# A change to a kernel

A Trainium2 kernel in Tile. Each change is traced through the code before it is run; then its result is given, and at the end why.

## The inputs

From the reference program:

~~~python
D_MODEL = 1024
BATCH = 1
SEQ = 512
DEPTH = 2
GRID_W = 64
CTX_LEN = 256
N_MIXERS = 2
GLA_HEADS = 4
GLA_DK = D_MODEL // 2
GLA_DV = D_MODEL
GLA_DK_HEAD = GLA_DK // GLA_HEADS
GLA_DV_HEAD = GLA_DV // GLA_HEADS
GLA_LOW_RANK = 16
GLA_GATE_NORM = 16.0
GLA_CHUNK = 64
ROPE_BASE = 10000.0
NA_HEADS = 16
NA_HEAD_DIM = D_MODEL // NA_HEADS
NA_KH = 8
NA_KW = 16
D_FF = 2816
CONV_W = 3
EPS = 1e-6
BLOCK = 128
MLA_HEADS = 8
MLA_NOPE = 64
MLA_ROPE = 32
MLA_V = 64
MLA_Q_RANK = 384
MLA_KV_RANK = 256
SB_HEADS = 8
SB_DIM = 64
RET_HEADS = 8
RET_DK = 64
RET_DV = 64
BRANCH_WIDTH = 512
N_BRANCH = 3
D_FF_2 = 4 * D_MODEL
IN_SIZES = (MLA_Q_RANK, MLA_KV_RANK, MLA_ROPE,
            SB_HEADS * SB_DIM, SB_HEADS * SB_DIM, SB_HEADS * SB_DIM,
            RET_HEADS * RET_DK, RET_HEADS * RET_DK, RET_HEADS * RET_DV, RET_HEADS * RET_DV,
            N_BRANCH * D_MODEL)
D_IN = sum(IN_SIZES)
_drawn_inputs = setup_inputs
def setup_inputs(seed=0):
    out = dict(first_inputs(seed))
    for name, value in second_inputs(seed + 1).items():
        if name != "x":
            out[name + "_2"] = value
    return out
def setup_inputs(seed=0):
    import zlib
    import numpy as np
    out = dict(_drawn_inputs(seed))
    spreads = {}
    factors = {'norm1_g': 4.853,
     'norm2_g': 4.669,
     'ffn_conv_b': 7.171,
     'gla_a_b': 4.37,
     'gla_norm_g': 8.0,
     'na_rpb': 8.0,
     'norm_mix_g_2': 2.799,
     'mla_q_norm_g_2': 8.0,
     'mla_kv_norm_g_2': 8.0,
     'ret_norm_g_2': 6.805,
     'final_norm_g_2': 8.12,
     'norm_mlp_g_2': 5.118}
    for name, (base, spread) in spreads.items():
        noise = np.random.default_rng([zlib.crc32(name.encode()), seed]).standard_normal(out[name].shape)
        drawn = base * np.exp(spread * noise) if base else spread * noise
        out[name] = __import__('jax').numpy.asarray(drawn.astype(out[name].dtype))
    for name, factor in factors.items():
        out[name] = (out[name] * factor).astype(out[name].dtype)
    return out
~~~

## The kernel

This version passes the check below. Parts that the changes do not touch are left out, as marked.

~~~python
from contextlib import ExitStack
import numpy as np
import concourse.bass as bass
import concourse.tile as tile
from concourse import mybir
F32 = mybir.dt.float32
F32R = mybir.dt.float32r
U32 = mybir.dt.uint32
I32 = mybir.dt.int32
AF = mybir.ActivationFunctionType
ALU = mybir.AluOpType
AX = mybir.AxisListType
PSUM = bass.MemoryType.PSUM
P = 128
NL = 512
NC = 256
NT = NL + NC
KD = 8
EPS = 1e-6
NEG = -1.0e30
VEC = {}
# ... lines 22 to 37 left out
        ("ident", P), ("ones", P), ("invr", 1), ("invm", 1), ("sgr", 1), ("sgm", 1), ("pio2", 1),
        ("uf", P), ("ub", P), ("ident2", P),
        ("mask_sb", P), ("blk64", P), ("tri_sb", P), ("neg_sb", P), ("neg_mla", P), ("nones", P),
    ):
        CON[name] = (off, n)
        off += n
    return off
NCON = _con_layout()
NCON0 = CON["uf"][0]
SEGS = (8, 7, 7)
T2 = 16
TA = 11
TH = 10
NAF = (1.24, 0.58)
FILL = (0.9, 1.8, 1.2)
AW = 4
AEV = 2.5
GF = (0.95, 1.2)
LEVELS = (64, 32, 16, 8, 4, 2, 1)
def _constants():
    i = np.arange(P)
    row, col = i[:, None], i[None, :]
    c = np.zeros((P, NCON), np.float32)
    def put(name, a):
        o, n = CON[name]
        c[:, o:o + n] = a
    put("ident", np.eye(P))
# ... lines 65 to 89 left out
    sg = np.where((i // 32) % 2 == 0, -1.0, 1.0)[:, None]
    rope = np.stack([np.cos(ang.astype(np.float64)), sg * np.sin(ang.astype(np.float64))], 1)
# ... lines 92 to 122 left out
def _lay_out(inp):
# ... lines 124 to 126 left out
    out["cT"] = np.ascontiguousarray(g["ctx"][0].reshape(NC, KD, P).transpose(2, 1, 0))
    c2 = np.stack([g["c"][0], g["c_ctx"]], 0)
    out["c2"] = np.ascontiguousarray(c2.reshape(2, KD, P).transpose(2, 1, 0)).reshape(P, 16)
    aw, ab = [], []
    for l in range(2):
        w = g["ada_w"][l].reshape(KD, P, 6, KD, 4, 32)
        b = g["ada_b"][l].reshape(6, KD, P)
        for va, vb in ((1, 0), (2, 3), (4, 5)):
# ... lines 135 to 138 left out
            else:
                aw.append(s.transpose(0, 1, 4, 2, 3, 5).reshape(KD, P, 2048))
            ab.append(np.concatenate([b[va], b[vb]], 0).T)
    out["ada_w"] = np.ascontiguousarray(np.stack(aw, 0))
# ... lines 143 to 166 left out
    out["gla_wo"] = _wt(g["gla_w_out"][0], 8, P)
    for l in range(2):
        out[f"ffn_in{l}"] = _wt(g["ffn_w_in"][l], 8, P)
        wo = g["ffn_w_out"][l]
        c0 = 0
        for s, n in enumerate(SEGS):
            out[f"ffn_out{l}{s}"] = _wt(wo[c0 * P:(c0 + n) * P], n, P)
# ... lines 174 to 176 left out
    out["na_wo"] = _wt(g["na_w_out"][0], 8, P)
# ... lines 178 to 199 left out
def weave(main, filler, scale=1.0):
    debt = 0.0
    for w in main:
        debt += w * scale
        while debt > 0:
            c = next(filler, None)
            if c is None:
                debt = 0.0
                break
            debt -= c
def mixed(main, side, every):
    t = 0.0
    for w in main:
        yield w
        t += w
        if t >= every:
            t -= every
            c = next(side, None)
            if c is not None:
                yield c
def drain(gen):
    for _ in gen:
        pass
class Net:
    def __init__(self, tc, io):
# ... lines 225 to 231 stand in the diff
        return self.ps.tile([P, 1024], F32, tag="s2", bufs=2, name="s2")
    def mm(self):
        return self.ps.tile([P, 512], F32, tag="mm", bufs=self.nmm, name="mm")
    def con(self, name):
        o, n = CON[name]
        if o >= NCON0:
            b, t = self.cst2
            return t[:, o - b:o - b + n]
        return self.cst[:, o:o + n]
    def load_con(self, pool, first, last, queue=None):
# ... lines 242 to 245 left out
    def vec(self, name, j, n=1):
        o, _ = VEC[name]
# ... lines 248 to 252 left out
    def exp_ln(self, after=None):
# ... lines 254 to 262 left out
    def prefetch(self, *srcs):
        self.ready = [self.weight(s, s.shape[-1]) for s in srcs]
    def weight(self, src, n):
        nc = self.nc
        if self.ready:
            return self.ready.pop(0)
        st = self.W.tile([P, 1024], F32, tag="wst", bufs=2, name="wst")
        nc.sync.dma_start(out=st[:, :n], in_=src)
        hi = self.W.tile([P, 1024], F32R, tag="whi", bufs=3, name="whi")
        lo = self.W.tile([P, 1024], F32R, tag="wlo", bufs=3, name="wlo")
        nc.scalar.activation(out=hi[:, :n], in_=st[:, :n], func=AF.Copy)
        nc.vector.tensor_tensor(out=lo[:, :n], in0=st[:, :n], in1=hi[:, :n].bitcast(F32), op=ALU.subtract)
        return hi, lo
    def split(self, hi, lo, src):
        self.nc.scalar.activation(out=hi, in_=src, func=AF.Copy)
        self.nc.vector.tensor_tensor(out=lo, in0=src, in1=hi.bitcast(F32), op=ALU.subtract)
    def mm3(self, outs, whi, wlo, xs, first, last):
        nc = self.nc
        for o, (xh, xl) in zip(outs, xs):
            nc.tensor.matmul(o, whi, xh, start=first, stop=False)
        for o, (xh, xl) in zip(outs, xs):
            nc.tensor.matmul(o, whi, xl, start=False, stop=False)
        for o, (xh, xl) in zip(outs, xs):
            nc.tensor.matmul(o, wlo, xh, start=False, stop=last)
    def setup(self, ctx):
        tc, nc, io = self.tc, self.nc, self.io
        ent = ctx.enter_context
        self.C = ent(tc.tile_pool(name="const", bufs=1))
        self.W = ent(tc.tile_pool(name="wts", bufs=1))
# ... lines 292 to 295 left out
    def rstd(self, out, acc, n, feats, ps=None):
        nc = self.nc
        for o in range(0, n, 512):
            e = min(n, o + 512)
            z = self.mm()[:, :e - o] if ps is None else ps[:, o:e]
# ... lines 301 to 303 left out
    def gada(self, sg, pool, tags, lag=0):
        nc, io = self.nc, self.io
        ps = self.ps.tile([P, 512], F32, tag="ad", bufs=1, name="ad")
        steps = [(kc, half) for kc in range(KD) for half in range(2)]
        st = []
        for i in range(len(steps) + lag):
            if i < len(steps):
                kc, half = steps[i]
                t = self.sb(pool, [P, 1024], *tags[i % len(tags)])
                nc.sync.dma_start(out=t, in_=io["ada_w"][sg - 1, kc, :, half * 1024:(half + 1) * 1024])
                st.append(t)
            if i >= lag:
                kc, half = steps[i - lag]
                for gg in range(2):
                    g = 2 * half + gg
                    nc.tensor.matmul(ps[32 * g:32 * g + 32, :], self.scT[:, kc, :],
# ... lines 320 to 323 left out
        nc.vector.transpose(out=t[:, :512], in_=ps)
        m = self.C.tile([P, 16, 2], F32, name=f"mod{sg}")
        b = self.vec("ada_b", 16 * sg, 16).unsqueeze(2).to_broadcast([P, 16, 2])
        nc.vector.tensor_tensor(out=m, in0=t[:, :512].rearrange("p (j r) -> p j r", r=32)[:, :, 0:2], in1=b, op=ALU.add)
        self.mod[sg] = m
    def ada0(self, pool, tags):
        nc, io = self.nc, self.io
        ps = self.ps.tile([P, 512], F32, tag="ad", bufs=1, name="ad")
# ... lines 332 to 340 left out
        m = self.mod[0] = self.C.tile([P, 16, 2], F32, name="mod0")
        gs = self.C.tile([P, 8, 2], F32, name="gs0")
        yield gs
        for q in range(4):
            for kc in range(KD):
                for g in range(4):
                    o = (kc % 2) * 512 + g * P
                    nc.tensor.matmul(ps[32 * g:32 * g + 32, q * P:q * P + P], self.scT[:, kc, :],
                                     st[4 * q + kc // 2][:, o:o + P], start=(kc == 0), stop=(kc == KD - 1),
                                     skip_group_check=True)
            t = self.sb(pool, [P, NT], "gl", 2)[:, :P]
            nc.vector.transpose(out=t, in_=ps[:, q * P:q * P + P])
# ... lines 353 to 357 left out
            nc.vector.scalar_tensor_tensor(out=gs[:, J], in0=m[:, J], scalar=1.0,
# ... lines 359 to 363 left out
    def gains(self, sg, half, gname, l):
        nc = self.nc
        gs = self.C.tile([P, 8, 2], F32, name=f"gs{sg}")
        g = self.vec(gname, 8 * l, 8).unsqueeze(2).to_broadcast([P, 8, 2])
        nc.vector.scalar_tensor_tensor(out=gs, in0=self.mod[sg][:, 8 * half:8 * half + 8, :], scalar=1.0, in1=g,
                                       op0=ALU.add, op1=ALU.mult)
        return gs
    def sumsq(self, pool, x, k, parts, tags):
        nc = self.nc
        lo, hi = min(p[0] for p in parts), max(p[1] for p in parts)
        acc = self.sb(pool, [P, hi], *tags["acc"])
        for j in range(k):
            sq = self.sb(pool, [P, hi], *tags["sq"]) if j else acc
            for p in parts:
# ... lines 378 to 381 left out
    def token_rstd(self, pool, x, parts, tags, ps=None):
        lo, hi = min(p[0] for p in parts), max(p[1] for p in parts)
        self.exp_ln()
        acc = self.sumsq(pool, x, KD, parts, tags)
        rs = self.sb(tags.get("keep", pool), [P, hi], *tags["rs"])
        self.rstd(rs[:, lo:hi], acc[:, lo:hi], hi - lo, 1024, ps)
        return rs
    def modulate(self, pool, x, gs, sh, shoff, hh, hl, parts, tags, perm=False, rs=None):
        nc = self.nc
        hi = max(p[1] for p in parts)
        if rs is None:
            rs = self.token_rstd(pool, x, parts, tags)
        for j in range(KD):
            t = self.sb(pool, [P, hi], *tags["sq"])
            for a, b, r in parts:
                nc.vector.scalar_tensor_tensor(out=t[:, a:b], in0=x[:, j, a:b], scalar=gs[:, j, r:r + 1], in1=rs[:, a:b],
                                               op0=ALU.mult, op1=ALU.mult)
            for a, b, r in parts:
                bias = sh[:, shoff + j, r:r + 1]
                u, h, l = t[:, a:b], hh[:, j, a:b], hl[:, j, a:b]
                if perm and a == NC:
                    u = u.rearrange("p (r b c) -> p b r c", r=8, b=4)
                    h, l = (z.rearrange("p (b r c) -> p b r c", b=4, r=8) for z in (h, l))
                    nc.scalar.activation(out=h, in_=u, func=AF.Identity, bias=bias)
                    nc.scalar.activation(out=t[:, a:b], in_=t[:, a:b], func=AF.Identity, bias=bias)
                    nc.vector.tensor_tensor(out=l, in0=u, in1=h.bitcast(F32), op=ALU.subtract)
                else:
                    nc.scalar.activation(out=h, in_=u, func=AF.Identity, bias=bias)
                    nc.vector.scalar_tensor_tensor(out=l, in0=u, scalar=bias, in1=h.bitcast(F32), op0=ALU.add,
                                                   op1=ALU.subtract)
    def modulate0(self, pool, x, gs, sh, shoff, hh, hl, parts, tag, js):
        nc = self.nc
        for j in js:
            u = self.sb(pool, [P, NT], *tag)
            for a, b, r in parts:
                sc, bi = gs[:, j, r:r + 1], sh[:, shoff + j, r:r + 1]
                nc.scalar.activation(out=hh[:, j, a:b], in_=x[:, j, a:b], func=AF.Identity, scale=sc, bias=bi)
                nc.gpsimd.tensor_scalar(out=u[:, a:b], in0=x[:, j, a:b], scalar1=sc, scalar2=bi, op0=ALU.mult,
                                        op1=ALU.add)
            lo, hi = min(p[0] for p in parts), max(p[1] for p in parts)
            nc.vector.tensor_tensor(out=hl[:, j, lo:hi], in0=u[:, lo:hi], in1=hh[:, j, lo:hi].bitcast(F32),
                                    op=ALU.subtract)
    def start(self, x):
        nc, io = self.nc, self.io
        c2 = self.C.tile([P, KD, 2], F32, name="c2")
        nc.sync.dma_start(out=c2, in_=io["c2"].rearrange("p (k r) -> p k r", r=2))
        nc.gpsimd.dma_start(out=self.cst, in_=io["con"][:, :NCON0])
        nc.gpsimd.dma_start(out=self.vecs, in_=io["vecs"])
        for j in range(0, KD, 2):
            nc.sync.dma_start(out=x.t[j // 2][:, :, NC:NT], in_=io["xT"][:, j:j + 2, :])
            nc.scalar.dma_start(out=x.t[j // 2][:, :, 0:NC], in_=io["cT"][:, j:j + 2, :])
        self.scT = self.C.tile([P, KD, 32], F32, name="scT")
# ... lines 434 to 439 stand in the diff
        next(ada0)
        w3 = [self.weight(io["gla_a1"][0, 0], 512), self.weight(io["gla_qkr"][0, 0], 1024)]
        gs0 = next(ada0)
        w3.append(self.weight(io["gla_qkr"][4, 0], 1024))
        xs = [[(hh[:, k, NC:NT], hl[:, k, NC:NT]), (hh[:, k, 0:NC], hl[:, k, 0:NC])] for k in range(KD)]
        u = pool.tile([64, NT], F32, name="u")
        nc.vector.memset(u, 1.0)
        accs = [(self.mm(), self.mm())] + [(t[:, :512], t[:, 512:]) for t in (self.s2(), self.s2())]
        def first(js):
            for k in js:
                for i, ((pl, pc), (whi, wlo)) in enumerate(zip(accs, w3)):
                    m = P if i else 64
                    self.mm3([pl[:m, :], pc[:m, :NC]], whi[:, m * k:m * k + m], wlo[:, m * k:m * k + m], xs[k],
                             k == 0, k == KD - 1)
        for q in range(5):
            if q < 4:
                next(ada0)
                for j in range(2 * q, 2 * q + 2):
                    nc.vector.tensor_tensor(out=x[:, j, :], in0=x[:, j, :], in1=rs, op=ALU.mult)
                self.modulate0(pool, x, gs0, self.mod[0], 8, hh, hl, [(0, NC, 1), (NC, NT, 0)], ("E", 3),
# ... lines 460 to 470 left out
        for d in range(2):
            nc.scalar.activation(out=u[32 * d:32 * d + 16, NC:NT], in_=pl[32 * d:32 * d + 16, :], func=AF.Copy)
            nc.scalar.activation(out=u[32 * d:32 * d + 16, 0:NC], in_=pc[32 * d:32 * d + 16, :NC], func=AF.Copy)
        self.tap("u", u)
        def proj(piece):
            whi, wlo = self.weight(io["gla_qkr"][piece, 0], 1024)
            pl, pc = self.mm(), self.mm()
            for k in range(KD):
                self.mm3([pl, pc[:, :NC]], whi[:, P * k:P * k + P], wlo[:, P * k:P * k + P], xs[k], k == 0, k == KD - 1)
                if k < KD - 1:
                    yield 0.98
            return pl, pc
# ... lines 483 to 485 left out
        def qk_proj(h):
            qk = QK[h] = self.sb(pool, [P, 2, NT], "qk", 2)
            raw = self.sb(pool, [P, 2, NL], "rw", 2)
            for i, sc in ((0, P ** -0.5), (1, 1.0)):
                pl, pc = accs[1 + i] if h == 0 else (yield from proj(h + 4 * i))
                nc.scalar.activation(out=raw[:, i, :], in_=pl, func=AF.Copy, scale=sc)
                nc.scalar.activation(out=qk[:, i, 0:NC], in_=pc[:, :NC], func=AF.Copy, scale=sc)
                yield 0.98
            sw = self.sb(pool, [P, 2, NL], "rw", 2)
            for b in range(4):
                s = b ^ 1
                nc.scalar.dma_start(out=sw[32 * b:32 * b + 32], in_=raw[32 * s:32 * s + 32])
            cs = rope[:, 0:1, :].to_broadcast([P, 2, NL])
            sn = rope[:, 1:2, :].to_broadcast([P, 2, NL])
            nc.vector.tensor_tensor(out=qk[:, :, NC:NT], in0=raw, in1=cs, op=ALU.mult)
            nc.gpsimd.tensor_tensor(out=sw, in0=sw, in1=sn, op=ALU.mult)
            nc.vector.tensor_tensor(out=qk[:, :, NC:NT], in0=qk[:, :, NC:NT], in1=sw, op=ALU.add)
            self.tap(f"qk{h}", qk)
        def v_proj(h):
            v = V[h] = self.sb(pool, [P, 6, 256], "v", 1)
            w2 = [self.weight(io["gla_v"][h, i], 1024) for i in range(2)]
            for n2 in range(3):
                pv = self.mm()
                for m in range(2):
                    n = 2 * n2 + m
                    for k in range(KD):
                        whi, wlo = w2[k // 4]
                        ws = slice(256 * (k % 4), 256 * (k % 4) + 256)
                        o = pv[:, 256 * m:256 * m + 256]
                        xh, xl = hh[:, k, n * P:n * P + P], hl[:, k, n * P:n * P + P]
                        nc.tensor.matmul(o, xh, whi[:, ws], start=(k == 0), stop=False)
                        nc.tensor.matmul(o, xh, wlo[:, ws], start=False, stop=False)
                        nc.tensor.matmul(o, xl, whi[:, ws], start=False, stop=(k == KD - 1))
# ... lines 519 to 525 left out
        def r_proj(h):
            sr = SR[h] = self.sb(pool, [P, 2, NT], "sr", 1)
            for i in range(2):
                pl, pc = yield from proj(8 + 2 * h + i)
                self.act(out=sr[:, i, NC:NT], in_=pl, func=AF.Silu)
                self.act(out=sr[:, i, 0:NC], in_=pc[:, :NC], func=AF.Silu)
                yield 0.98
            self.exp_ln()
        def gates(h, B):
            bc = B["bc"] = self.sb(pool, [P, 2, NT], "bc", 1)
            ls = []
            for d in range(2):
                z = self.s2()
# ... lines 539 to 541 left out
                l = self.sb(pool, [P, NT], "gl", 2)
# ... lines 543 to 556 left out
        def level_e(ln, bc, qk):
# ... lines 558 to 560 left out
            def half(t, s):
# ... lines 562 to 568 left out
            nc.vector.tensor_tensor(out=half(E[:, 1, :], 0), in0=bm, in1=half(b, 0), op=ALU.subtract)
            nc.vector.tensor_tensor(out=half(E[:, 1, :], 1), in0=cm, in1=half(c, 1), op=ALU.subtract)
# ... lines 571 to 573 left out
        def decays(d, B, qk):
            f = self.sb(pool, [P, 2, NT], "F", 2)
            bd = B["bc"][:, d, :]
# ... lines 577 to 584 left out
            B["F", d], B["dec", d] = f, dec
        def intra(h, B):
            yield from gates(h, B)
            qk, bc = QK[h], B["bc"]
            A = B["A"] = self.sb(pool, [P, 6, P], "A", 1)
            ap_ = self.s2()
# ... lines 591 to 593 left out
            nc.vector.tensor_tensor(out=A, in0=chunks(ap_[:, :NT]),
# ... lines 595 to 597 left out
            for ln in range(len(LEVELS)):
                if ln + 1 < len(LEVELS):
                    Es.append(level_e(ln + 1, bc, qk))
                if ln in (3, 5):
                    decays((ln - 3) // 2, B, qk)
                E = Es[ln]
                lp = self.s2()
# ... lines 605 to 607 left out
                nc.vector.copy_predicated(A, lev[:, ln:ln + 1, :].bitcast(U32).to_broadcast([P, 6, P]),
                                          chunks(lp[:, :NT]))
                yield 3.0
            self.tap(f"A{h}", A)
        def inter(h, B):
            qk, A, v, sr = QK[h], B["A"], V[h], SR[h]
            S, kts = [], []
            for d in range(2):
                tp = self.s2()
                for n in range(6):
                    nc.tensor.transpose(tp[:, n * P:n * P + P], B["F", d][:, 1, n * P:n * P + P], self.con("ident"))
                kt = self.sb(pool, [P, NT], "gl", 2)
                nc.scalar.activation(out=kt, in_=tp[:, :NT], func=AF.Copy)
                kts.append(kt)
                yield 1.0
            for d in range(2):
                order = (0, 1, 2, 3, 4, 5) if d == 0 else (1, 0, 5, 4, 3, 2)
                states = {order[0]: None}
                for i, n in enumerate(order[:5]):
                    if i % 4 == 0:
                        dp = self.s2()
# ... lines 629 to 633 left out
                    else:
                        nc.vector.scalar_tensor_tensor(out=s, in0=states[n], scalar=B["dec", d][:, n:n + 1], in1=o,
# ... lines 636 to 639 left out
            y = B["y"] = self.sb(pool, [P, 2, NT], "y", 1)
            for n0, cnt in ((0, 4), (4, 2)):
                op = self.s2()
                w = cnt * P
                t0 = n0 * P
                for dv in range(2):
                    for m in range(cnt):
                        n = n0 + m
                        o = op[:, 512 * dv + m * P:512 * dv + m * P + P]
                        terms = [(v[:, n, P * dv:P * dv + P], A[:, n, :])]
                        for d in range(2):
                            if S[d][n] is not None:
                                terms.append((S[d][n][:, P * dv:P * dv + P], B["F", d][:, 0, n * P:n * P + P]))
# ... lines 653 to 655 left out
                yh = y[:, :, t0:t0 + w]
                ov = op.rearrange("p (e t) -> p e t", e=2)[:, :, :w]
                nc.vector.tensor_copy(yh, ov)
                sq = self.sb(pool, [P, 2, NT], "E", 3)
                nc.scalar.activation(out=sq[:, :, :w], in_=yh, func=AF.Square)
                nc.vector.tensor_tensor(out=sq[:, 0, :w], in0=sq[:, 0, :w], in1=sq[:, 1, :w], op=ALU.add)
                yield 3.0
                rs = self.sb(pool, [P, NT], "gl", 2)
                self.rstd(rs, sq[:, 0, :w], w, 256, self.s2())
                nc.vector.tensor_tensor(out=yh, in0=yh, in1=rs[:, :w].unsqueeze(1).to_broadcast([P, 2, w]), op=ALU.mult)
                for dv in range(2):
                    nc.vector.scalar_tensor_tensor(out=yh[:, dv, :], in0=yh[:, dv, :], scalar=self.vec("gla_norm_g", dv),
                                                   in1=sr[:, dv, t0:t0 + w], op0=ALU.mult, op1=ALU.mult)
        def ada():
            for sg in range(1, 6):
                yield from self.gada(sg, pool, (("aw", AW),), AW - 1)
# ... lines 672 to 677 stand in the diff
            B = {}
# ... lines 679 to 707 stand in the diff
                    pv = o.rearrange("p (b r c) -> p r b c", b=4, r=8)
                    xv, xo = (t.rearrange("p (r b c) -> p r b c", r=8, b=4) for t in (x[:, n, a:b], perm[:, n, :]))
                    for b4 in range(4):
                        nc.vector.scalar_tensor_tensor(out=xo[:, :, b4], in0=pv[:, :, b4], scalar=gsc, in1=xv[:, :, b4],
                                                       op0=ALU.mult, op1=ALU.add)
# ... lines 713 to 718 stand in the diff
        mod = self.mod[sg]
        def proj(piece):
            outs = [self.mm() for _ in parts]
            whi, wlo = self.weight(io[f"ffn_in{l}"][piece, 0], 1024)
            for k in range(KD):
                self.mm3([o[:, :b - a] for o, (a, b, r) in zip(outs, parts)], whi[:, P * k:P * k + P],
                         wlo[:, P * k:P * k + P], [(hh[:, k, a:b], hl[:, k, a:b]) for a, b, r in parts],
                         k == 0, k == KD - 1)
            return outs
        c0 = 0
        for s, cnt in enumerate(SEGS):
            hid = []
            for n in range(c0, c0 + cnt):
                cv = self.sb(pool, [P, hi], *tcv)
                w0, w1, w2 = (self.vec("conv_w", 66 * l + 22 * i + n) for i in range(3))
                for o, (a, b, r) in zip(proj(n), parts):
# ... lines 735 to 741 left out
                for o, (a, b, r) in zip(proj(22 + n), parts):
                    nc.vector.tensor_tensor(out=cv[:, a:b], in0=o[:, :b - a], in1=cv[:, a:b], op=ALU.mult)
                yh = self.sb(pool, [P, hi], *tyh, F32R)
                yl = self.sb(pool, [P, hi], *tyl, F32R)
                self.split(yh[:, lo:hi], yl[:, lo:hi], cv[:, lo:hi])
                hid.append((yh, yl))
            c0 += cnt
            self.block1_out(f"ffn_out{l}{s}", cnt, lambda k: hid[k][0], lambda k: hid[k][1], x, sg, 1, parts)
    def na(self, hh, hl, yh, yl, pool):
        nc, io = self.nc, self.io
        msk = pool.tile([P, 7, P], F32, name="namask")
        nc.scalar.dma_start(out=msk, in_=io["namask"].rearrange("p (n q) -> p n q", q=P))
        LAT, CTX = slice(NC, NT), slice(0, NC)
        KR = ((0, 2), (0, 3), (1, 4), (2, 4))
        BO = (0, 2, 2, 5)
        lat = [(hh[:, j, LAT], hl[:, j, LAT]) for j in range(KD)]
        ctx = [(hh[:, j, CTX], hl[:, j, CTX]) for j in range(KD)]
        qs, ks, vs, live = {}, {}, {}, {}
        def proj(p):
            q = qs[p] = [self.sb(pool, [P, NL], "q", 4, F32R) for _ in range(2)]
            k = ks[p] = [self.sb(pool, [P, NT], "k", 4, F32R) for _ in range(2)] + [self.sb(pool, [P, NT], "kl", 2, F32R)]
            half = (slice(0, 64), slice(64, 128))
            def keys(o, cols):
                for e, R in enumerate(half):
                    nc.scalar.activation(out=k[e][R, cols], in_=o[R], func=AF.Copy)
                for e, R in enumerate(half):
                    nc.vector.tensor_tensor(out=k[2][R, cols], in0=o[R], in1=k[e][R, cols].bitcast(F32), op=ALU.subtract)
            o = yield from self.gproj(io["na_qk"][p, 0], lat, KD)
            for e, R in enumerate(half):
                nc.scalar.activation(out=q[e][R], in_=o[R], func=AF.Copy, scale=0.125)
            for e, R in enumerate(half):
                nc.vector.scalar_tensor_tensor(out=q[e][half[1 - e]], in0=o[R], scalar=0.125, in1=q[e][R].bitcast(F32),
                                               op0=ALU.mult, op1=ALU.subtract)
            yield 0.65
            w = self.weight(io["na_qk"][8 + p, 0], 1024)
            o = yield from self.gproj(None, lat, KD, w=w)
            keys(o, LAT)
            yield 0.65
            o = yield from self.gproj(None, ctx, KD, w=w, n=NC)
            keys(o, CTX)
            for e, R in enumerate(half):
                nc.vector.tensor_copy(k[e][half[1 - e]], k[e][R].bitcast(F32))
            yield 0.33
            if p % 2 == 0:
                v = vs[p // 2] = self.sb(pool, [P, 6, 256], "v", 2)
                w2 = [self.weight(io["na_v"][p // 2, i], 1024) for i in range(2)]
                for n2 in range(3):
                    pv = self.mm()
                    for m in range(2):
                        n = 2 * n2 + m
                        o = pv[:, 256 * m:256 * m + 256]
                        for j in range(KD):
                            wh, wl = w2[j // 4]
                            ws = slice(256 * (j % 4), 256 * (j % 4) + 256)
                            xh, xl = hh[:, j, n * P:n * P + P], hl[:, j, n * P:n * P + P]
                            nc.tensor.matmul(o, xh, wh[:, ws], start=(j == 0), stop=False)
                            nc.tensor.matmul(o, xh, wl[:, ws], start=False, stop=False)
                            nc.tensor.matmul(o, xl, wh[:, ws], start=False, stop=(j == KD - 1))
                            if j < KD - 1:
                                yield 0.33
                        if m:
                            nc.scalar.activation(out=v[:, 2 * n2:2 * n2 + 2, :], func=AF.Copy,
                                                 in_=pv.rearrange("p (m e) -> p m e", m=2))
                        yield 0.33
# ... lines 806 to 819 left out
        def scores(h, b):
# ... lines 821 to 823 left out
            q, k, kl, bm = qs[p][e], ks[p][e], ks[p][2], live["bm"]
# ... lines 825 to 828 left out
            s = self.ps.tile([P, 512], F32, tag="sl", bufs=2, name="sl")
            c = sc[:, 256 * (b % 2):256 * (b % 2) + 256]
            for o, cols in ((s[:, :w], slice(NC + k0 * P, NC + k1 * P)), (c, CTX)):
# ... lines 832 to 841 left out
            pt = self.sb(pool, [P, 640], "P", 3)
            self.act(out=pt[:, :w], in_=S[:, :w], func=AF.Exp, bias=m[:, 0:1], accum_out=m[:, 2:3])
            self.act(out=pt[:, w:w + NC], in_=c, func=AF.Exp, bias=m[:, 0:1], accum_out=m[:, 3:4])
            nc.vector.tensor_tensor(out=m[:, 2:3], in0=m[:, 2:3], in1=m[:, 3:4], op=ALU.add)
            nc.vector.reciprocal(out=m[:, 2:3], in_=m[:, 2:3])
            nc.vector.tensor_scalar(out=pt[:, :w + NC], in0=pt[:, :w + NC], scalar1=m[:, 2:3], scalar2=None, op0=ALU.mult)
            live[h, b] = pt
        def trans(h, b):
            pt = live.pop((h, b))
            n = KR[b][1] - KR[b][0] + 2
            tp = self.ps.tile([P, 1024], F32, tag="tp", bufs=1, name="tp")
# ... lines 853 to 860 left out
        def mix(h, b):
            p, e = h // 2, h % 2
            if e == 0 and b == 0:
                live["po"] = self.ps.tile([P, 512], F32, tag="po", bufs=1, name="po")
# ... lines 865 to 870 left out
            if e == 1 and b == 3:
                self.split(yh[:, p, :], yl[:, p, :], po)
        def attend(h0):
            steps = [(h, b) for h in range(2 * h0, 2 * h0 + 2) for b in range(4)]
            for st in steps:
                live["q"].append(st)
                scores(*st)
                yield 1.0
                if len(live["q"]) > 2:
                    trans(*live["q"][-3])
                    yield 1.0
                if len(live["q"]) > 3:
                    mix(*live["q"][-4])
                    yield 1.0
# ... lines 885 to 896 stand in the diff
        mix(*q[-2])
        mix(*q[-1])
    def tables(self, keep, pool):
        nc, io = self.nc, self.io
        pos = self.sb(pool, [P, NL], "ta", TA, I32)
        nc.scalar.dma_start(out=pos, in_=io["pos"].to_broadcast([P, NL]))
        pf = self.sb(pool, [P, NL], "ta", TA)
        nc.vector.tensor_copy(pf, pos)
        magic = 12582912.0
        c1 = 6.28125
# ... lines 907 to 909 left out
        for name in ("r", "m"):
# ... lines 911 to 924 left out
            nc.vector.tensor_scalar(out=sn, in0=sn, scalar1=self.con("sg" + name), scalar2=None, op0=ALU.mult)
# ... lines 926 to 942 left out
    def refine(self, r, ps, feats, tmp):
# ... lines 944 to 946 left out
        nc.scalar.activation(out=v, in_=ps[:, :n], func=AF.Identity, scale=1.0 / feats, bias=self.eps)
# ... lines 948 to 950 left out
    def ma(self):
        return self.ps.tile([P, NL], F32, tag="ma", bufs=4, name="ma")
    def colsum(self, acc, tok=False):
        nc = self.nc
        ps = self.ma()
        if tok:
            for n in range(4):
                nc.tensor.matmul(ps[:, n:n + 1], acc[:, n * P:n * P + P], self.con("ones")[:, 0:1], start=True, stop=True)
            return ps[:, 0:4]
        nc.tensor.matmul(ps, self.con("ones"), acc, start=True, stop=True)
        return ps
    def rs(self, out, ps, feats, tmp):
        self.act(out=out, in_=ps, func=AF.Ln, scale=1.0 / feats, bias=self.eps)
        self.act(out=out, in_=out, func=AF.Exp, scale=-0.5)
        self.refine(out, ps, feats, tmp)
    def norm2(self, pool, x, g, xh, xl, first, proj, pre=None, toks=(False,)):
        nc = self.nc
        ta = lambda: self.sb(pool, [P, NL], "ta", TA)
        self.prefetch(*first)
        accs = [ta() for _ in range(1 + (pre is not None))]
        self.exp_ln()
        for j in range(KD):
# ... lines 973 to 975 left out
            for acc, sc in zip(accs, (1.0, None if pre is None else pre[:, j:j + 1])):
# ... lines 977 to 980 left out
        out = [[proj(0)]]
        for tok in toks:
            n = 4 if tok else NL
            r = self.sb(pool, [P, n], "rst", 1) if tok else self.sb(self.X, [P, n], "rsb", 1)
            if pre is None:
                self.rs(r, self.colsum(accs[0], tok), 1024, ta)
            else:
                r1, r2 = ta()[:, :n], ta()[:, :n]
                self.rs(r1, self.colsum(accs[0], tok), 1024, ta)
                nc.vector.tensor_tensor(out=r, in0=r1, in1=r1, op=ALU.mult)
                nc.vector.tensor_tensor(out=r, in0=r, in1=self.colsum(accs[1], tok), op=ALU.mult)
                self.rs(r2, r, 1024, ta)
# ... lines 993 to 1001 left out
    def gproj(self, src, xs, kc, col0=0, stride=P, m=P, w=None, n=NL):
        whi, wlo = w or self.weight(src, kc * stride)
# ... lines 1004 to 1017 left out
    def mix(self, l, x, xd, xh, xl, pool):
        nc, io = self.nc, self.io
# ... lines 1020 to 1026 left out
        def proj(piece):
            return self.fproj(io[f"w_in{l}"][piece, 0], xs, KD)
# ... lines 1029 to 1062 left out
        def scaled(out, ps, sc=None):
# ... lines 1064 to 1068 left out
        sb = []
# ... lines 1070 to 1153 left out
        half = (slice(0, 64), slice(64, 128))
# ... lines 1155 to 1181 left out
        def mla_scores(h, b):
# ... lines 1183 to 1193 left out
            B = slice(b * P, b * P + P)
# ... lines 1195 to 1247 left out
        fill = fill_a()
        weave(mla(), fill, FILL[0])
        drain(fill)
# ... lines 1251 to 1377 left out
        def ret_av(h, s):
# ... lines 1379 to 1383 left out
            if e == 1 and s == 3:
# ... lines 1385 to 1388 left out
                rs = ta()
                self.act(out=rs, in_=vp, func=AF.Ln, bias=self.eps)
                self.act(out=rs, in_=rs, func=AF.Exp, scale=-0.5)
                nc.vector.tensor_tensor(out=rs, in0=yp, in1=rs, op=ALU.mult)
# ... lines 1393 to 1395 left out
                nc.vector.scalar_tensor_tensor(out=rs, in0=rs, scalar=self.vec("ret_norm_g", 4 * l + p), in1=g,
                                               op0=ALU.mult, op1=ALU.mult)
                yc.append(out_pair(rs))
# ... lines 1399 to 1408 left out
        fill = fill_b()
        weave(stick(), fill, FILL[1])
        drain(fill)
        fill = fill_c(1, yb)
        weave(retention(), fill, FILL[2])
        drain(fill)
# ... lines 1415 to 1428 left out
    def mlp(self, l, x, xh, xl, pool):
        nc, io = self.nc, self.io
        xs = [(xh[:, k, :], xl[:, k, :]) for k in range(KD)]
        def proj(n):
            return self.fproj(io[f"w_up{l}"][n, 0], xs, KD)
        ahead, rsb = self.norm2(pool, x, self.vec("norm_mlp_g", 8 * l, 8), xh, xl,
                                [io[f"w_up{l}"][i, 0] for i in (0, 1)], proj)
        for s in range(4):
            hid = []
            for n in range(8):
                o = ahead.pop(0) if ahead else proj(8 * s + n)
                t = self.sb(pool, [P, NL], "tf", 4)
                nc.vector.scalar_tensor_tensor(out=t, in0=o, scalar=0.0, in1=rsb, op0=ALU.max, op1=ALU.mult)
                yh = self.sb(pool, [P, NL], "ty", 10, F32R)
                yl = self.sb(pool, [P, NL], "ta", TA, F32R)
                nc.gpsimd.tensor_tensor(out=t, in0=t, in1=t, op=ALU.mult)
                self.split(yh, yl, t)
                hid.append((yh, yl))
# ... lines 1447 to 1454 left out
class _Tokens:
    def __init__(self, ctx, lat):
        self.ctx, self.lat = ctx, lat
    def __getitem__(self, key):
        p, j, t = key
        if t.start >= NC:
            return self.lat[p, j, t.start - NC:t.stop - NC]
        return self.ctx[p, j, t]
def emit(tc, io):
    nc = tc.nc
    net = Net(tc, io)
    with ExitStack() as top:
        net.setup(top)
        LATP, CTXP = (NC, NT, 0), (0, NC, 1)
        with ExitStack() as b1:
            pool = lambda n: tc.tile_pool(name=n, bufs=1)
# ... lines 1471 to 1479 stand in the diff
                x = _Chunks([net.sb(G, [P, 2, NT], *t) for t in (("F", 2), ("F", 2), ("y", 1), ("sr", 1))])
                net.start(x)
                rs = net.token_rstd(G, x, [(0, NT)], dict(acc=("A", 1), rs=("bc", 1), sq=("gl", 2)))
                net.gla(x, rs, hh, hl, yd, G)
            X = top.enter_context(tc.tile_pool(name="x2", bufs=1, side="right"))
            net.X = X
            x2 = X.tile([P, KD, NL], F32, name="x2")
            for j in range(0, KD, 2):
                nc.scalar.dma_start(out=x2[:, j:j + 2, :], in_=io["xT"][:, j:j + 2, :])
            with ExitStack() as f:
                XC = f.enter_context(pool("XC"))
                xc = XC.tile([P, KD, NC], F32, name="xc")
                for j in range(0, KD, 2):
# ... lines 1493 to 1505 stand in the diff
                net.modulate(F, x, gs, net.mod[3], 8, hh, hl, [CTXP, LATP], tags, perm=True)
            with ExitStack() as f:
                N = f.enter_context(pool("N"))
                NY = f.enter_context(tc.tile_pool(name="NY", bufs=1, side="right"))
                yh = NY.tile([P, KD, NL], F32R, name="nyh")
                yl = NY.tile([P, KD, NL], F32R, name="nyl")
# ... lines 1512 to 1519 stand in the diff
        with ExitStack() as b2:
            net.nmm = 3
            net.ps = b2.enter_context(tc.tile_pool(name="psum2", bufs=1, space=PSUM))
            H = b2.enter_context(tc.tile_pool(name="H2", bufs=1))
            xh = H.tile([P, KD, NL], F32R, name="xh")
            xl = H.tile([P, KD, NL], F32R, name="xl")
            TB = b2.enter_context(tc.tile_pool(name="TB", bufs=1))
            DR = b2.enter_context(tc.tile_pool(name="spill", bufs=1, space=bass.MemoryType.DRAM))
            xd = DR.tile([P, KD, NL], F32, name="xd")
            G = b2.enter_context(tc.tile_pool(name="G2", bufs=1))
            gs = net.gains(5, 0, "norm2_g", 1)
            parts = [(0, NL, 0)]
            net.modulate(G, x2, gs, net.mod[4], 8, xh, xl, parts, dict(sq=("ta", TA)), rs=rs)
            net.ffn(1, x2, xh, xl, 5, G, parts, ("tf", 4), ("ty", 10), ("ta", TA))
            net.tables(TB, G)
            for l in range(2):
                net.mix(l, x2, xd, xh, xl, G)
                net.mlp(l, x2, xh, xl, G)
            net.exp_ln()
            ta = lambda: net.sb(G, [P, NL], "ta", TA)
# ... lines 1540 to 1545 left out
            rs = ta()
            net.rs(rs, net.colsum(acc), 1024, ta)
            for j in range(KD):
                o = ta()
                nc.vector.scalar_tensor_tensor(out=o, in0=x2[:, j, :], scalar=net.vec("final_norm_g", j), in1=rs,
# ... lines 1551 to 1557 left out
    io = {}
    for name, a in arrays.items():
        io[name] = nc.dram_tensor(name, a.shape, mybir.dt.from_np(a.dtype), kind="ExternalInput").ap()
# ... lines 1561 to 1566 left out
~~~

## The check

Each version is built for the chip and then run in the instruction-level simulator with its race detector on. The run must end, and the outputs must be finite and agree with the reference within bounds. A version can fail by a data race, a semaphore race, a deadlock, NaN or inf, wrong values, a read of memory that it has not written, or a refusal by the build. The simulator fills memory that was never written with NaN and refuses most reads of bytes that still belong to an earlier tile. Tile gives a tile its slot at its first write; tiles of one tag take their slots in the order in which the code first writes them, while other ready work may be reordered; a deadlock over slots is found when the kernel is built.

## Change 1, to the kernel above

~~~diff
--- before.py
+++ after.py
@@ -225,7 +225,7 @@
         self.tc, self.nc, self.io = tc, tc.nc, io
         self.tap = lambda name, ap: None
         self.pre = self.other = None
-        self.ready = []
+        self.ready, self.begun = [], {}
     def sb(self, pool, shape, tag, bufs=1, dt=F32):
         return pool.tile(list(shape), dt, tag=tag, bufs=bufs, name=tag)
     def s2(self):
@@ -434,6 +434,11 @@
         nc.vector.memset(self.scT, 0.0)
         self.act(out=self.scT[:, :, 0:2], in_=c2, func=AF.Silu)
         self.mod = {}
+    def gla_alloc(self, n):
+        if n % 4 >= 2:
+            t = self.s2()
+            return [t[:, :512], t[:, 512:]]
+        return [self.mm(), self.ps.tile([P, 512], F32, tag="ad", bufs=1, name="ad") if n % 2 else self.mm()]
     def gla(self, x, rs, hh, hl, yd, pool):
         nc, io = self.nc, self.io
         ada0 = self.ada0(pool, [("aw", AW)] * AW + [("qk", 2)] * 2 + [("v", 1)] + [("rw", 2)] * 2)
@@ -672,6 +677,13 @@
         def seq(*g):
             for x in g:
                 yield from x
+        def reload():
+            for k in range(6):
+                t = self.sb(pool, [P, 1024], "aw", AW)
+                nc.sync.dma_start(out=t[:, :NT], in_=yd[:, k, :])
+                self.split(hh[:, k, :], hl[:, k, :], t[:, :NT])
+                yield 0.6
+        wo = lambda k: hh[:, k, :], lambda k: hl[:, k, :], [(NC, NT, 0), (0, NC, 1)]
         side = ada()
         drain(qk_proj(0))
         for h in range(4):
@@ -679,29 +691,37 @@
             fill = mixed(seq(v_proj(h), r_proj(h)), side, AEV)
             weave(intra(h, B), fill, GF[0])
             drain(fill)
-            fill = mixed(qk_proj(h + 1), side, AEV) if h < 3 else side
+            fill = mixed(qk_proj(h + 1), side, AEV) if h < 3 else seq(side, reload(), self.out_ahead(
+                "gla_wo", KD, *wo, 6, self.gla_alloc))
             weave(inter(h, B), fill, GF[1])
             drain(fill)
             if h < 3:
                 nc.gpsimd.dma_start(out=yd[:, 2 * h:2 * h + 2, :], in_=B["y"])
-        y = B["y"]
-        for h in range(3):
-            for dv in range(2):
-                k = 2 * h + dv
-                t = self.sb(pool, [P, 1024], "aw", AW)
-                nc.sync.dma_start(out=t[:, :NT], in_=yd[:, k, :])
-                self.split(hh[:, k, :], hl[:, k, :], t[:, :NT])
         for dv in range(2):
-            self.split(hh[:, 6 + dv, :], hl[:, 6 + dv, :], y[:, dv, :])
-    def block1_out(self, wname, K, hh, hl, x, sg, half, parts, perm=None):
-        nc, io = self.nc, self.io
+            self.split(hh[:, 6 + dv, :], hl[:, 6 + dv, :], B["y"][:, dv, :])
+    def out_step(self, wname, K, hh, hl, parts, n, ks, alloc=None):
+        if n not in self.begun:
+            outs = alloc(n) if alloc else [self.mm() for _ in parts]
+            self.begun[n] = outs, self.weight(self.io[wname][n, 0], K * P)
+        outs, (whi, wlo) = self.begun[n]
+        for k in ks:
+            self.mm3([o[:, :b - a] for o, (a, b, r) in zip(outs, parts)], whi[:, P * k:P * k + P], wlo[:, P * k:P * k + P],
+                     [(hh(k)[:, a:b], hl(k)[:, a:b]) for a, b, r in parts], k == 0, k == K - 1)
+        return outs
+    def out_ahead(self, wname, K, hh, hl, parts, cut, alloc=None):
+        for n in range(2):
+            self.out_step(wname, K, hh, hl, parts, n, (), alloc)
+        for k in range(cut):
+            for n in range(2):
+                self.out_step(wname, K, hh, hl, parts, n, (k,))
+                yield sum(0.65 * (b - a) / NL for a, b, r in parts)
+        self.cut = cut
+    def block1_out(self, wname, K, hh, hl, x, sg, half, parts, perm=None, alloc=None):
+        nc = self.nc
         gate = self.mod[sg]
+        begun = len(self.begun)
         for n in range(KD):
-            outs = [self.mm() for _ in parts]
-            whi, wlo = self.weight(io[wname][n, 0], K * P)
-            for k in range(K):
-                self.mm3([o[:, :b - a] for o, (a, b, r) in zip(outs, parts)], whi[:, P * k:P * k + P],
-                         wlo[:, P * k:P * k + P], [(hh(k)[:, a:b], hl(k)[:, a:b]) for a, b, r in parts], k == 0, k == K - 1)
+            outs = self.out_step(wname, K, hh, hl, parts, n, range(self.cut if n < begun else 0, K), alloc)
             for o, (a, b, r) in zip(outs, parts):
                 gsc = gate[:, 8 * half + n, r:r + 1]
                 if perm is not None:
@@ -713,6 +733,7 @@
                 else:
                     nc.vector.scalar_tensor_tensor(out=x[:, n, a:b], in0=o[:, :b - a], scalar=gsc, in1=x[:, n, a:b],
                                                    op0=ALU.mult, op1=ALU.add)
+        self.begun = {}
     def ffn(self, l, x, hh, hl, sg, pool, parts, tcv, tyh, tyl):
         nc, io = self.nc, self.io
         lo, hi = min(p[0] for p in parts), max(p[1] for p in parts)
@@ -885,12 +906,12 @@
         sc = self.ps.tile([P, 512], F32, tag="sc", bufs=1, name="sc")
         live["q"] = []
         drain(proj(0))
+        wo = lambda k: yh[:, k], lambda k: yl[:, k], [(0, NL, 0)]
         for p in range(8):
-            fill = proj(p + 1) if p < 7 else iter(())
+            fill = proj(p + 1) if p < 7 else self.out_ahead("na_wo", KD, *wo, 7)
             weave(attend(p), fill, NAF[(p + 1) % 2])
             drain(fill)
         q = live["q"]
-        self.prefetch(*(io["na_wo"][i, 0] for i in (0, 1)))
         trans(*q[-2])
         mix(*q[-3])
         trans(*q[-1])
@@ -1471,9 +1492,10 @@
             H = b1.enter_context(pool("H"))
             hh = H.tile([P, KD, NT], F32R, name="hh")
             hl = H.tile([P, KD, NT], F32R, name="hl")
+            ps1 = ExitStack()
+            net.nmm = 3
+            net.ps = ps1.enter_context(tc.tile_pool(name="psum1", bufs=1, space=PSUM))
             with ExitStack() as g:
-                net.nmm = 3
-                net.ps = g.enter_context(tc.tile_pool(name="psum1", bufs=1, space=PSUM))
                 G = g.enter_context(pool("G"))
                 DR = g.enter_context(tc.tile_pool(name="yspill", bufs=1, space=bass.MemoryType.DRAM))
                 yd = DR.tile([P, KD, NT], F32, name="yd")
@@ -1493,13 +1515,16 @@
                     nc.scalar.dma_start(out=xc[:, j:j + 2, :], in_=io["cT"][:, j:j + 2, :])
                 x = _Tokens(xc, x2)
                 F = f.enter_context(pool("F0"))
-                net.nmm = 8
-                net.ps = f.enter_context(tc.tile_pool(name="psum1", bufs=1, space=PSUM))
-                net.block1_out("gla_wo", KD, lambda k: hh[:, k, :], lambda k: hl[:, k, :], x, 1, 0, [LATP, CTXP])
+                net.block1_out("gla_wo", KD, lambda k: hh[:, k, :], lambda k: hl[:, k, :], x, 1, 0, [LATP, CTXP],
+                               alloc=net.gla_alloc)
                 gs = net.gains(2, 0, "norm2_g", 0)
                 tags = dict(acc=("acc", 1), rs=("rs", 1), sq=("cv", 3))
+                rs = net.token_rstd(F, x, [CTXP, LATP], tags)
+                ps1.close()
+                net.nmm = 8
+                net.ps = f.enter_context(tc.tile_pool(name="psum2", bufs=1, space=PSUM))
                 net.prefetch(*(net.io["ffn_in0"][i, 0] for i in (0, 22)))
-                net.modulate(F, x, gs, net.mod[1], 8, hh, hl, [CTXP, LATP], tags)
+                net.modulate(F, x, gs, net.mod[1], 8, hh, hl, [CTXP, LATP], tags, rs=rs)
                 net.ffn(0, x, hh, hl, 2, F, [LATP, CTXP], ("cv", 3), ("yh", 9), ("yl", 9))
                 gs = net.gains(3, 0, "norm1_g", 1)
                 net.prefetch(*(net.io["na_qk"][i, 0] for i in (0, 8)))
@@ -1512,8 +1537,6 @@
                 net.nmm = 2
                 with tc.tile_pool(name="psum2", bufs=1, space=PSUM) as net.ps:
                     net.na(hh, hl, yh, yl, N)
-                net.nmm = 8
-                with tc.tile_pool(name="psum3", bufs=1, space=PSUM) as net.ps:
                     net.block1_out("na_wo", KD, lambda k: yh[:, k], lambda k: yl[:, k], x2, 4, 0, [(0, NL, 0)], perm=x2)
                     net.prefetch(*(net.io["ffn_in1"][i, 0] for i in (0, 22)))
                     rs = net.token_rstd(N, x2, [(0, NL)], dict(acc=("P", 3), rs=("rsb", 1), sq=("T", 3), keep=X))
~~~

### Trace

1. Hunks in order.
- `Net.__init__`: adds `self.begun = {}`.
- `gla_alloc`: takes PSUM from tags `s2`, `mm` and `ad`.
- `gla`: adds `reload()`, the tuple `wo`, and `out_ahead("gla_wo", KD, *wo, 6, ...)` as filler of `inter(3)`; the old reload block goes.
- `block1_out`: split into `out_step` and `out_ahead`, with `self.cut` and `self.begun`.
- `na`: `out_ahead("na_wo", KD, *wo, 7)` becomes the filler of `attend(7)`; the `na_wo` prefetch goes.
- `emit`: `psum1` lives in its own `ExitStack` until after a hoisted `token_rstd`; then `psum2` with eight `mm`. The `psum3` pool goes and its body runs in the `na` pool with `nmm = 2`.

2. PSUM during the GLA part. `s2` is [P, 1024] fp32, two banks, bufs 2: four banks. `mm` is 3, `ad` is 1. The sum is 8, so it fits. `out_ahead` allocates n=0 -> `mm`, `mm`; n=1 -> `mm`, `ad`. That uses all three `mm` and the one `ad`. Does `inter(3)` need an `mm` while these are held open? Its printed allocations are `self.s2()`, and `self.rstd(rs, ..., 256, self.s2())` passes `ps`, so the `self.mm()` branch is not taken. `ad` was last used by `gada` for sg=5; `seq(side, reload(), ...)` finishes that first. In `block1_out`, n=2 and n=3 take the two `s2`, n=4 takes two `mm` freed by the evacuation of n=0 (and n=1), n=5 `mm` and `ad`, n=6,7 `s2`. Every older holder is evacuated earlier in code order, so no slot cycle appears.

3. Accumulation bits. The Trainium skill (PSUM — Partial Sum Buffer) says a first matmul clears bits over its whole bank and written quadrants. Each part of an open group has a bank of its own: an `mm` tile is one bank, `t[:, :512]` and `t[:, 512:]` are different banks. Other matmuls woven in between go to other banks, so the partial sums stay.

4. Data for the GLA filler. `reload` for k=0..5 overwrites `hh[:, k, :]`. Who still reads the old contents? `v_proj(3)` and `r_proj(3)` are drained before `inter(3)`, and `qk_proj(3)` was drained in h=2, so all old readers precede in code. `yd[:, 0:6]` was stored after h=0, 1, 2. `out_ahead` with cut 6 reads k=0..5, only after `reload` ends. k=6,7 are split from `B["y"]` after the drain and read by `range(6, 8)`. For n=2..7 `n < begun` is 2 < 2, false, so `range(0, 8)`. This place holds. `wo` is a tuple of two lambdas and a list, so the star call binds `hh, hl, parts`, then cut and alloc.

5. Weights. The filler takes two `whi`/`wlo` pairs of three; `inter` takes none in its printed lines. `block1_out` n=2 takes the third, n=3 reuses the slot of n=0, whose last matmul is already emitted.

6. Pool lifetimes. `token_rstd` before `ps1.close()` takes two `mm` of three for columns 0..512 and 512..768. `modulate(..., rs=rs)` gets [P, 768] covering both parts. `psum1` is the only open PSUM pool when it closes. For the FFN, `begun` was reset to `{}`, so `self.cut` is not consulted.

7. PSUM in `na`: `mm` 2, `tp` two banks, `po` 1, `sc` 1, `sl` 2: eight banks. The filler at p=7 holds both `mm`; `proj` is finished by then. `trans`, `mix` and `scores` use the other tags. It fits.

8. Data for the `na` filler. It reads `yh[:, k]` for k=0..6. Is each written before its read is emitted? The writer is in `mix`: `if e == 1 and b == 3: self.split(yh[:, p, :], yl[:, p, :], po)`. So `yh[:, 6]` is written by `mix(13, 3)`. `live["q"]` persists across p, and `attend` runs `mix(*live["q"][-4])`. At the end of `attend(6)` the queue ends (13,0), (13,1), (13,2), (13,3); the last mix was (13,0). So the write of `yh[:, 6]` belongs to `attend(7)`.

9. Main steps of `attend(7)`, numbering the yields of 1.0:
- step (14,0): scores y1, trans(13,2) y2, mix(13,1) y3.
- step (14,1): scores y4, trans(13,3) y5, mix(13,2) y6.
- step (14,2): scores y7, trans(14,0) y8, mix(13,3) y9.
`yh[:, 6]` and `yl[:, 6]` are thus emitted between y8 and y9.

10. Filler pulls. The scale is `NAF[(7 + 1) % 2]` = 1.24. Each pull costs 0.65 * 512/512 = 0.65 and emits one (k, n): pulls 1,2 are k=0, pulls 11,12 are k=5, pulls 13,14 are k=6. Debt by hand:
- y1: 1.24, two pulls, -0.06.
- y2: 1.18, two pulls, -0.12.
- y3: 1.12, two pulls, -0.18 (6 so far).
- y4: 1.06, two, -0.24. y5: 1.00, two, -0.30. y6: 0.94, two, -0.36 (12 so far).
- y7: 0.88, pull 13 leaves 0.23, pull 14 leaves -0.42.
So both k=6 steps are emitted after y7, two main yields before mix(13,3).

11. k=5 for comparison: `yh[:, 5]` comes from mix(11,3) at step (12,2) of `attend(6)`, well before. Only k=6 is early.

12. Could ordering be restored? Dependencies follow the code order of accesses: the matmul reading `yh[:, 6]` precedes the split in the trace, so the split becomes a write after that read. `yh` is a fresh tile of `NY`, and the printed writes to its plane 6 are only that split. The reads of `yh[:, 6, 0:512]` and `yl[:, 6, 0:512]` meet bytes this tile never wrote. For n=0 and n=1 nothing later recomputes k=6, since `block1_out` does `range(7, 8)`.

13. The rest: `block1_out("na_wo")` with two `mm` rotates, k=7 follows the last `mix`, and `token_rstd` over 512 columns takes one `mm`. No other fault in the printed lines.

14. Weighing: the GLA half holds; its riskiest read, `hh[:, 5]`, is closed by `seq`. The neighbourhood half should fail on every schedule, because the k=6 operand is read before its only write in code. The forecast is a refused read of unwritten memory; NaN in the output would be the consequence if the read were let through.

Verdict before the run: it reads memory that it has not written, or goes out of bounds (chance of passing: 4 in 100).

### Result

The version read memory that it had not written, or went out of bounds.

~~~text
RuntimeError: Attempt to read data for sbuf tensor nyh_8338 (id: 718) accessed memory that's potentially conflicting with
  - E_3176 (line 230, 
~~~

## Trying a fix

Step 10, with steps 8, 9 and 12, found this fault. `nyh` in the message is `yh`, refused at its unwritten plane 6; `E_3176` is the tile whose bytes were there, and the cut message hides the rest. The cut must stop at 6, the planes finished before `attend(7)`.

~~~diff
--- before.py
+++ after.py
@@ -909,5 +909,5 @@
         wo = lambda k: yh[:, k], lambda k: yl[:, k], [(0, NL, 0)]
         for p in range(8):
-            fill = proj(p + 1) if p < 7 else self.out_ahead("na_wo", KD, *wo, 7)
+            fill = proj(p + 1) if p < 7 else self.out_ahead("na_wo", KD, *wo, 6)
             weave(attend(p), fill, NAF[(p + 1) % 2])
             drain(fill)
~~~

The filler now reads planes 0 to 5 only, the last of them written by `mix(11, 3)` in `attend(6)`. `self.cut` becomes 6, so `block1_out` adds planes 6 and 7 for n=0 and n=1 after the last `mix`, each plane once. Banks and weight slots are unchanged: both `mm` and two weight pairs stay held. The remaining risk is a left-out line of `na` or a fault later in the shared two-`mm` pool, which the early stop hid. Chance of passing: 90 in 100.

The patched version passed the check.

The cut message names the tile but not the plane; plane 6 follows from the code, and the pass bears it out, since the patch removes only the filler's reads of that plane. The patched version was run in the simulator, not on a chip. The patch cures the fault. It gives up only the filler's two k=6 steps, for n=0 and n=1, which `block1_out` now runs with k=7. Cut 7 could stay if the filler held k=6 back until `mix(13, 3)` is emitted. No run tested the GLA hunks alone.

## Why change 1 failed

The deciding rule is the check's own: the simulator refuses most reads of bytes that still belong to an earlier tile, and it refused this matmul's. Tile takes its dependencies from the order in which the code makes the accesses, so it does not make a matmul traced before the only printed write of its operand wait for it. Before the change, `block1_out` ran after the last `mix`.

By the code a chip would be harmed: output blocks n=0 and n=1 would sum stale bytes for k=6, and `range(7, 8)` never recomputes them.

The trace in hindsight. Steps 8 to 10 decided it, and they hold: the writer of plane 6, the yield that emits it, and the debt count. The result is a refused read, as step 14 forecast. Its remark that NaN would follow if the read were let through does not fit the message: the bytes belonged to the earlier tile `E_3176`, so the read would have met what that tile left there, not the NaN of memory never written. The doubts on the GLA half (PSUM tags, `reload`, early close of `psum1`) are settled for the simulator by the patched version, which keeps those lines. Steps 2, 5 and 7 rest partly on left-out lines of `inter`, `scores` and `trans` for which tags are taken.

To carry over. When a paced filler consumes slices that the main generator writes, find the yield at which the last needed slice is written and run the pace arithmetic to the first pull that reads it. Include any lag of the pipeline that carries a write into the next call.
